# A change to a kernel

A Trainium2 kernel in Tile. Each change is traced through the code before it is run; then its result is given, and at the end why.

## The inputs

From the reference program:

~~~python
D_MODEL = 1024
BATCH = 1
SEQ = 1024
DEPTH = 1
DEC_BATCH = 8
DEC_SEQ = 16
PAST_LEN = 512
CHUNK = 64
EPS = 1e-6
SSD_HEADS = 16
SSD_HEAD_DIM = 64
D_SSM = SSD_HEADS * SSD_HEAD_DIM
SSD_GROUPS = 2
D_STATE = 128
CONV_W = 4
D_CONV = D_SSM + 2 * SSD_GROUPS * D_STATE
FOX_HEADS = 8
FOX_HEAD_DIM = 64
D_FOX = FOX_HEADS * FOX_HEAD_DIM
Q_BLOCK = 128
D_MIX = D_SSM + D_FOX
SPLIT_SIZES = (D_SSM, D_CONV, SSD_HEADS, D_FOX, D_FOX, D_FOX, FOX_HEADS)
D_IN_PROJ = sum(SPLIT_SIZES)
D_FF = 4 * D_MODEL
kernel_name = "hybrid_ssd_fox_streaming_step"
_first_inputs = setup_inputs
_narrow_inputs = setup_inputs
~~~

The reference program's inputs, by name, type and shape:

~~~text
x_prompt: float32 [1, 1024, 1024]
x_sample: float32 [8, 16, 1024]
cache_k: float32 [1, 8, 512, 8, 64]
cache_v: float32 [1, 8, 512, 8, 64]
cache_logf: float32 [1, 8, 512, 8]
state_ssm: float32 [1, 8, 16, 64, 128]
state_conv: float32 [1, 8, 3, 1536]
norm1_w: float32 [1, 1024]
w_in: float32 [1, 1024, 4120]
conv_w: float32 [1, 4, 1536]
conv_b: float32 [1, 1536]
dt_bias: float32 [1, 16]
A_log: float32 [1, 16]
D_skip: float32 [1, 16]
ssd_norm_w: float32 [1, 1024]
f_bias: float32 [1, 8]
q_norm_w: float32 [1, 64]
k_norm_w: float32 [1, 64]
w_out: float32 [1, 1536, 1024]
norm2_w: float32 [1, 1024]
w_up: float32 [1, 1024, 4096]
w_down: float32 [1, 4096, 1024]
~~~

## The kernel

This version passes the check below. Parts that the changes do not touch are left out, as marked.

~~~python
from contextlib import contextmanager
import concourse.bass as bass
import concourse.tile as tile
from concourse import mybir
F32 = mybir.dt.float32
F32R = mybir.dt.float32r
I32 = mybir.dt.int32
AF = mybir.ActivationFunctionType
ALU = mybir.AluOpType
AX = mybir.AxisListType
PSUM = bass.MemoryType.PSUM
DRAM = bass.MemoryType.DRAM
P = 128
D_MODEL = 1024
SEQ = 1024
NB = 8
TS = 16
PAST = 512
T = SEQ + NB * TS
NT = T // P
NTP = SEQ // P
TB = 384
NTB = T // TB
KD = D_MODEL // P
HS = 16
HF = 8
DF = 4096
EPS = 1e-6
NEG = -1e30
class Trunk:
    def __init__(self, nc, tc, I, O):
        self.nc, self.tc, self.I, self.O = nc, tc, I, O
        self.n = 0
    def pool(self, name, bufs=1, side="left", space=None):
        kw = dict(name=name, bufs=bufs, reuse_waits="tile")
        if space is not None:
            kw["space"] = space
        else:
            kw["side"] = side
        g = self.tc.tile_pool(**kw)
        return g
    def t(self, pool, shape, dt, tag, bufs=None):
        self.n += 1
        kw = {} if bufs is None else {"bufs": bufs}
        return pool.tile(shape, dt, tag=tag, name=f"{tag}_{self.n}", **kw)
    def psum(self, tag):
        return self.t(self.pp[tag], [P, 512], F32, tag)
    def small(self):
        i = self.iu
        self.iu = (i + 1) % (4 * len(self.pu))
        return self.pu[i % len(self.pu)][:, (i // len(self.pu)) * P:(i // len(self.pu) + 1) * P]
    @contextmanager
    def later(self, by=1000000):
        self.tc.cur_priority += by
        try:
            yield
        finally:
            self.tc.cur_priority -= by
    def rsqrt(self, pool, v, out, n):
        nc = self.nc
        ti = self.t(pool, [P, n], I32, "rs_i")
        y = self.t(pool, [P, n], F32, "rs_y")
        a = self.t(pool, [P, n], F32, "rs_a")
        xh = self.t(pool, [P, n], F32, "rs_x")
        nc.vector.tensor_scalar(ti, v.bitcast(I32), 1, None, op0=ALU.logical_shift_right)
        nc.vector.tensor_scalar(y.bitcast(I32), ti, -1.0, float(0x5F3759DF), op0=ALU.mult, op1=ALU.add)
        nc.vector.tensor_scalar(xh, v, -0.5, None, op0=ALU.mult)
        for it in range(3):
            nc.vector.tensor_tensor(a, y, y, op=ALU.mult)
            nc.vector.tensor_tensor(a, a, xh, op=ALU.mult)
            nc.vector.scalar_tensor_tensor(out if it == 2 else y, a, 1.5, y, op0=ALU.add, op1=ALU.mult)
    def split(self, src, n, raw_pool, pool, tag, bufs, lo="v"):
        nc = self.nc
        raw = self.t(raw_pool, [P, n], F32, "wraw")
        nc.sync.dma_start(raw, src)
        w = self.t(pool, [P, 2, n], F32R, tag, bufs)
        nc.scalar.activation(w[:, 0, :], raw, AF.Copy)
        eng = nc.vector if lo == "v" else nc.gpsimd
        eng.tensor_tensor(w[:, 1, :], raw, w[:, 0, :].bitcast(F32), op=ALU.subtract)
        return w
    def mm(self, out, lhsT, rhs, start, stop):
        self.nc.tensor.matmul(out, lhsT, rhs, start=start, stop=stop)
    def consts(self):
        nc, I = self.nc, self.I
        p = self.cp0
        c = self.c = {}
        ones = c["ones"] = self.t(p, [P, P], F32, "ones")
        nc.vector.memset(ones, 1.0)
        ident = c["ident"] = self.t(p, [P, P], F32, "ident")
        nc.gpsimd.affine_select(ident, ones, pattern=[[-1, P]], compare_op=ALU.is_equal,
                                fill=0.0, base=0, channel_multiplier=1)
        p = self.c2
        tri = c["tri"] = self.t(p, [P, P], F32, "tri")
        nc.gpsimd.affine_select(tri, ones, pattern=[[1, P]], compare_op=ALU.is_ge,
                                fill=0.0, base=0, channel_multiplier=-1)
        sl = c["sl"] = self.t(p, [P, P], F32, "sl")
        nc.gpsimd.affine_select(sl, ones, pattern=[[-1, P]], compare_op=ALU.is_gt,
                                fill=0.0, base=0, channel_multiplier=1)
        bon = c["bon"] = self.t(self.cp, [P, P], F32, "bon")
        nc.gpsimd.affine_select(bon, ones, pattern=[[-TS, NB], [0, TS]], compare_op=ALU.is_ge,
                                fill=0.0, base=0, channel_multiplier=1)
        nc.gpsimd.affine_select(bon, bon, pattern=[[TS, NB], [0, TS]], compare_op=ALU.is_ge,
                                fill=0.0, base=TS - 1, channel_multiplier=-1)
        btri = c["btri"] = self.t(p, [P, P], F32, "btri")
        nc.gpsimd.affine_select(btri, bon, pattern=[[1, P]], compare_op=ALU.is_ge,
                                fill=0.0, base=0, channel_multiplier=-1)
        self.w1 = self.t(self.c2, [P, KD], F32, "w1")
        nc.sync.dma_start(self.w1, I["n1w"])
    def load_x(self, tb, pr):
        nc, I = self.nc, self.I
        xh = self.t(self.xp, [P, 2, KD, TB], F32R, f"xh{tb}")
        self.xh.append(xh)
        for kp in range(KD // 2):
            x = self.t(pr, [P, 2, TB], F32, "x", 3)
            nc.sync.dma_start(x, I["xT"][tb, :, 2 * kp:2 * kp + 2, :])
            for j in range(2):
                k = 2 * kp + j
                nc.scalar.activation(xh[:, 0, k, :], x[:, j, :], AF.Copy, scale=self.w1[:, k:k + 1])
                nc.vector.scalar_tensor_tensor(xh[:, 1, k, :], x[:, j, :], self.w1[:, k:k + 1],
                                               xh[:, 0, k, :].bitcast(F32), op0=ALU.mult, op1=ALU.subtract)
            with self.later(300):
                nc.scalar.activation(x, x, AF.Square)
                if kp == 0:
                    acc = self.t(pr, [P, TB], F32, "sqacc", 1)
                    nc.vector.tensor_tensor(acc, x[:, 0, :], x[:, 1, :], op=ALU.add)
                else:
                    nc.vector.tensor_tensor(acc, acc, x[:, 0, :], op=ALU.add)
                    nc.vector.tensor_tensor(acc, acc, x[:, 1, :], op=ALU.add)
            yield
        ps = self.psum("t")
        for j in range(3):
            self.mm(ps[:, j:j + 1], acc[:, j * P:(j + 1) * P], self.c["ones"][:, 0:1], True, True)
        v = self.t(pr, [P, 3], F32, "ssum", 2)
        nc.vector.tensor_scalar(v, ps[:, 0:3], 1.0 / D_MODEL, EPS, op0=ALU.mult, op1=ALU.add)
# ... lines 135 to 138 left out
    def bcast_tok(self, pool, r, out):
        nc = self.nc
        ps = self.psum("t")
        for j in range(3):
            dg = self.t(pool, [P, P], F32, "diag", 2)
            nc.vector.tensor_scalar(dg, self.c["ident"], r[:, j:j + 1], None, op0=ALU.mult)
            self.mm(ps[:, j * P:(j + 1) * P], self.c["ones"], dg, True, True)
        nc.scalar.activation(out, ps[:, :TB], AF.Copy)
    def qkv(self):
        nc, I, O, c = self.nc, self.I, self.O, self.c
# ... lines 149 to 214 left out
                                nc.tensor.transpose(ps[:, j * P:(j + 1) * P], qkv[:, i0 + j, w * P:(w + 1) * P], c["ident"])
# ... lines 216 to 235 left out
                nc.tensor.transpose(ps[:, 0:P], qkv[:, NT - 1, 0:P], c["ident"])
                nc.tensor.transpose(ps[:, P:2 * P], qkv[:, NT - 1, P:2 * P], c["ident"])
# ... lines 238 to 240 left out
    def gates(self):
        nc, I, O, c = self.nc, self.I, self.O, self.c
        with self.pool("g1", 1) as p:
            N = NT * 24
# ... lines 245 to 269 left out
        nc, I, c = self.nc, self.I, self.c
        cp, dp = self.cp, self.dp
# ... lines 272 to 301 left out
            nc.tensor.transpose(pt[:, 0:P], fl(acs)[:, 0:128], c["ident"])
            nc.tensor.transpose(pt[0:HS, P:2 * P], fl(acs)[:, 128:144], c["ident"])
# ... lines 304 to 323 left out
            nc.tensor.transpose(pt[0:64, 0:P], fl(self.cF), c["ident"])
            nc.tensor.transpose(pt[0:HF, P:2 * P], cn, c["ident"])
# ... lines 326 to 346 left out
                nc.tensor.transpose(pt[0:64, j * P:(j + 1) * P], nk[:, j, :], c["ident"])
# ... lines 348 to 351 left out
        nc, I, O, c = self.nc, self.I, self.O, self.c
        dp = self.dp
        wp, wr, p = self.wp, self.wr, self.dtmp
        for cb in order:
# ... lines 356 to 414 left out
    def fox_prompt(self):
        nc, c = self.nc, self.c
        p = self.fsp
        if True:
            for g in range(4):
# ... lines 420 to 429 left out
                for i in range(NTP):
                    W = (i + 1) * P
# ... lines 432 to 437 left out
                    for h in range(2):
                        D = self.t(p, [P, SEQ], F32, "D", 5)
# ... lines 440 to 458 left out
                        else:
                            nc.scalar.activation(D[:, :W], D[:, :W], AF.Copy, scale=sl)
                        pt = self.t(p, [P, SEQ], F32, "pt", 3)
                        for a in range(np_):
                            lo, hi = a * 512, min(W, a * 512 + 512)
                            ps = self.psum("t")
                            for j in range(lo, hi, P):
                                nc.tensor.transpose(ps[:, j - lo:j - lo + P], D[:, j:j + P], c["ident"])
                            if h == 0:
                                nc.scalar.activation(pt[:, lo:hi], ps[:, :hi - lo], AF.Copy)
                            else:
                                nc.vector.tensor_copy(pt[:, lo:hi], ps[:, :hi - lo])
                        pts.append(pt)
                    o = (i % 4) * P
                    for j in range(i + 1):
                        for h in range(2):
                            self.mm(po[64 * h:64 * h + 64, o:o + P], v[:, j, 64 * h:64 * h + 64],
                                    pts[h][:, j * P:(j + 1) * P], j == 0, j == i)
                    if i % 4 == 3:
                        st = self.t(p, [P, 2, 512], F32R, "st", 1)
                        nc.scalar.activation(st[:, 0, :], po, AF.Copy)
                        nc.vector.tensor_tensor(st[:, 1, :], po, st[:, 0, :].bitcast(F32), op=ALU.subtract)
                        nc.sync.dma_start(self.mFd[g][:, :, (i - 3) * P:(i + 1) * P], st.bitcast(F32))
                    yield 0.7 * (i + 1)
    def fox_sample(self):
        nc, I, c = self.nc, self.I, self.c
        p = self.fsp
        if True:
            qb = self.t(p, [P, 4, NB, 32], F32, "qb", 1)
            nc.gpsimd.memset(qb, 0.0)
            q4 = self.qTs.rearrange("p g (b t) -> p g b t", t=TS)
            nc.vector.tensor_copy(qb[0:64, :, :, 0:TS], q4[0:64])
# ... lines 491 to 494 left out
            mk0 = self.t(p, [TS, TS], F32, "mk0", 1)
            nc.gpsimd.memset(mk0, 0.0)
            nc.gpsimd.affine_select(mk0, mk0, pattern=[[-1, TS]], compare_op=ALU.is_ge, fill=NEG, base=0, channel_multiplier=1)
            mkd = self.t(self.dp, [TS, TS], F32, "mkd")
            nc.sync.dma_start(mkd, mk0)
            for h in range(HF):
                sl = slice(h * TS, (h + 1) * TS)
                nc.sync.dma_start(cq[sl, :], self.cnTd[0, h].rearrange("(b t) -> t b", t=TS))
                nc.sync.dma_start(nbn[sl].rearrange("p b t -> p (b t)"), self.cnTd[1, h].partition_broadcast(TS))
                nc.sync.dma_start(mk[sl, :], mkd)
            psn = self.psum("s")
            for b in range(NB):
                for g in range(4):
                    self.mm(psn[32 * g:32 * g + 32, b * TS:(b + 1) * TS], qb[:, g, b, :],
                            self.kTs[:, g, b * TS:(b + 1) * TS], True, True)
            ln = self.t(p, [P, NB, TS], F32, "ln", 1)
            nc.vector.tensor_tensor(nbn, nbn, cq.unsqueeze(2).to_broadcast([P, NB, TS]), op=ALU.add)
# ... lines 512 to 514 left out
            for b in range(NB):
# ... lines 516 to 521 left out
                D = self.t(p, [P, PAST + P], F32, "D")
                for h in range(HF):
                    nc.sync.dma_start(D[h * TS:(h + 1) * TS, 0:PAST], self.nckTd[b * HF + h].partition_broadcast(TS))
                nc.gpsimd.memset(D[:, PAST:], 0.0)
                ps = self.psum("s")
                for g in range(4):
                    self.mm(ps[32 * g:32 * g + 32, :], qb[:, g, b, :], kt[g], True, True)
                sm = self.t(p, [P, 8], F32, "sm")
                nc.vector.tensor_scalar(D[:, 0:PAST], D[:, 0:PAST], cq[:, b:b + 1], None, op0=ALU.add)
                nc.vector.tensor_tensor_reduce(D[:, 0:PAST], ps, D[:, 0:PAST], 1.0, -3.4e38,
                                               op0=ALU.add, op1=ALU.max, accum_out=sm[:, 0:1])
                nc.vector.tensor_reduce(sm[:, 1:2], ln[:, b, :], axis=AX.X, op=ALU.max)
                nc.vector.tensor_reduce(sm[:, 2:3], sm[:, 0:2], axis=AX.X, op=ALU.max, negate=True)
                nc.scalar.activation(D[:, 0:PAST], D[:, 0:PAST], AF.Exp, bias=sm[:, 2:3], accum_out=sm[:, 3:4])
                dn = D[:, PAST + b * TS:PAST + (b + 1) * TS]
                nc.scalar.activation(dn, ln[:, b, :], AF.Exp, bias=sm[:, 2:3], accum_out=sm[:, 4:5])
                nc.vector.tensor_tensor(sm[:, 5:6], sm[:, 3:4], sm[:, 4:5], op=ALU.add)
                nc.vector.reciprocal(sm[:, 5:6], sm[:, 5:6])
                nc.vector.tensor_scalar(D, D, sm[:, 5:6], None, op0=ALU.mult)
                pt = self.t(p, [P, 5, P], F32, "pt")
                ps = self.psum("t")
                for j in range(4):
                    nc.tensor.transpose(ps[:, j * P:(j + 1) * P], D[:, j * P:(j + 1) * P], c["ident"])
                nc.scalar.activation(pt[:, 0:4, :].rearrange("p a b -> p (a b)"), ps, AF.Copy)
                ps = self.small()
                nc.tensor.transpose(ps, D[:, PAST:], c["ident"])
                nc.vector.tensor_copy(pt[:, 4, :], ps)
                po = self.small()
                for j in range(5):
                    for g in range(4):
                        rhs = v[j][:, g * P:(g + 1) * P] if j < 4 else self.vs[:, g, :]
                        self.mm(po[32 * g:32 * g + 32, :], pt[:, j, 32 * g:32 * g + 32], rhs, j == 0, j == 4)
                ot = self.t(p, [P, P], F32, "ot")
                nc.vector.tensor_copy(ot, po)
                ps = self.small()
                nc.tensor.transpose(ps, ot, c["ident"])
                p4 = ps.rearrange("p (g x) -> p g x", x=32)
                nc.vector.tensor_copy(oS[0:64, :, b * TS:(b + 1) * TS], p4[0:64, :, 0:TS])
                nc.vector.tensor_copy(oS[64:128, :, b * TS:(b + 1) * TS], p4[64:128, :, TS:32])
                yield 3.4
            for g in range(4):
                st = self.t(p, [P, 2, P], F32R, "st", 2)
                nc.scalar.activation(st[:, 0], oS[:, g], AF.Copy)
                nc.vector.tensor_tensor(st[:, 1], oS[:, g], st[:, 0].bitcast(F32), op=ALU.subtract)
                nc.sync.dma_start(self.mFd[g][:, :, SEQ:T], st.bitcast(F32))
            yield 0.1
    def ssd_load(self, g, ch, sx, nb):
        nc, p = self.nc, self.sp
        acsT = self.acsTd.rearrange("(c h) t -> c h t", h=HS)
        M = self.t(p, [P, 8, P], F32, "M", 3)
        nc.sync.dma_start(M, acsT[ch, 8 * g:8 * g + 8, :].partition_broadcast(P))
        bt = self.t(p, [P, P], F32, "bt", 3)
        nc.sync.dma_start(bt, self.bcD[g][ch])
        ct = self.t(p, [P, P], F32, "ct" + sx, nb)
        nc.sync.dma_start(ct, self.bcD[2 + g][ch])
        x = self.t(p, [P, 4, P], F32, "x", 3)
        nc.sync.dma_start(x, self.xD[g][ch].rearrange("b p t -> p b t"))
        E = self.t(p, [P, 4, P], F32, "E" + sx, nb)
        a2 = acsT[ch, 8 * g:8 * g + 8, :].rearrange("(j e) t -> e j t", e=2)
        for e in range(2):
            nc.sync.dma_start(E[64 * e:64 * e + 64], a2[e].partition_broadcast(64))
        return M, bt, ct, x, E
    def ssd_diag(self, g, ch, sx, nb):
        nc, c, p = self.nc, self.c, self.sp
        smp = ch == NTP
        M, bt, ct, x, E = self.ssd_load(g, ch, sx, nb)
        nc.gpsimd.affine_select(M, M, pattern=[[0, 8], [1, P]], compare_op=ALU.is_ge, fill=NEG, base=0, channel_multiplier=-1)
        if smp:
            M4 = M.rearrange("p h (b t) -> p h b t", t=TS)
            nc.gpsimd.affine_select(M4, M4, pattern=[[0, 8], [-TS, NB], [0, TS]], compare_op=ALU.is_ge, fill=NEG,
                                    base=0, channel_multiplier=1)
        for h in range(8):
            nc.scalar.activation(M[:, h, :], M[:, h, :], AF.Exp, bias=self.nacs[:, ch, 8 * g + h:8 * g + h + 1])
        nc.scalar.activation(E, E, AF.Exp)
        ps = self.small()
        self.mm(ps, bt, ct, True, True)
        cb = self.t(p, [P, P], F32, "cb", 2)
        nc.scalar.activation(cb, ps, AF.Copy)
        ps = self.small()
        nc.tensor.transpose(ps, bt, c["ident"])
        bk = self.t(p, [P, P], F32, "bk" + sx, nb)
        nc.scalar.activation(bk, ps, AF.Copy)
        nc.vector.tensor_tensor(M, M, cb.unsqueeze(1).to_broadcast([P, 8, P]), op=ALU.mult)
        ps = self.psum("t")
        for j in range(4):
            nc.tensor.transpose(ps[:, j * P:(j + 1) * P], x[:, j, :], c["ident"])
        xd = self.t(p, [P, 8, 64], F32, "xd", 2)
        nc.vector.tensor_tensor(xd, ps.rearrange("p (h d) -> p h d", d=64),
                                self.dt[:, ch, 8 * g:8 * g + 8].unsqueeze(2).to_broadcast([P, 8, 64]), op=ALU.mult)
        xt = self.t(p, [P, 8, 64], F32, "xt" + sx, nb)
        nc.gpsimd.tensor_tensor(xt, xd, self.tail[:, ch, 8 * g:8 * g + 8].unsqueeze(2).to_broadcast([P, 8, 64]), op=ALU.mult)
        pd = self.psum("o")
        for j in range(4):
            for e in range(2):
                h = 2 * j + e
                self.mm(pd[64 * e:64 * e + 64, j * P:(j + 1) * P], xd[:, h, :], M[:, h, :], True, True)
        y = self.t(p, [P, 4, P], F32, "y" + sx, 1 if smp else 3)
        pd4 = pd.rearrange("p (a b) -> p a b", b=P)
        for j in range(4):
            nc.vector.scalar_tensor_tensor(y[:, j, :], x[:, j, :], self.dsk[:, 4 * g + j:4 * g + j + 1], pd4[:, j, :],
                                           op0=ALU.mult, op1=ALU.add)
        return y, ct, E, bk, xt.rearrange("p h d -> p (h d)")
    def ssd(self, g, ch, st):
        nc, O, p = self.nc, self.O, self.sp
        y, ct, E, bk, xt = self.ssd_diag(g, ch, "", 2)
        if ch > 0:
            po = self.psum("s")
            for j in range(4):
                self.mm(po[:, j * P:(j + 1) * P], st[0][:, j * P:(j + 1) * P], ct, True, True)
            nc.vector.tensor_tensor(E, po.rearrange("p (a b) -> p a b", b=P), E, op=ALU.mult)
            nc.vector.tensor_tensor(y, y, E, op=ALU.add)
        pn = self.psum("t")
        self.mm(pn, bk, xt, True, True)
        sn = self.t(p, [P, 512], F32, f"st{g}", 2)
        if ch == 0:
            nc.vector.tensor_copy(sn, pn)
        else:
            nc.gpsimd.tensor_tensor(sn.rearrange("p (h d) -> p h d", d=64), st[0].rearrange("p (h d) -> p h d", d=64),
                                    self.dec[:, ch, 8 * g:8 * g + 8].unsqueeze(2).to_broadcast([P, 8, 64]), op=ALU.mult)
            nc.vector.tensor_tensor(sn, pn, sn, op=ALU.add)
        st[0] = sn
        if ch == NTP - 1:
            nc.sync.dma_start(O["pssm"][:, g * 512:(g + 1) * 512], sn)
        return y
    def ssd_sample(self):
        nc, I, O, c, p = self.nc, self.I, self.O, self.c, self.sp
        gs = []
        for g in range(2):
            gs.append(self.ssd_diag(g, NTP, f"s{g}", 1))
            yield
        self.ysmp = [a[0] for a in gs]
        for b in range(NB):
            ts = slice(b * TS, (b + 1) * TS)
            for g in range(2):
                y, ct, E, bk, xt = gs[g]
                sb = self.t(p, [P, 512], F32, "sb", 2)
                nc.sync.dma_start(sb, I["ssT"][b, :, g * 512:(g + 1) * 512])
                po = self.small()
                for j in range(4):
                    self.mm(po[:, j * TS:(j + 1) * TS], sb[:, j * P:(j + 1) * P], ct[:, ts], True, True)
                nc.vector.tensor_tensor(E[:, :, ts], po[:, 0:4 * TS].rearrange("p (a b) -> p a b", b=TS), E[:, :, ts], op=ALU.mult)
                nc.vector.tensor_tensor(y[:, :, ts], y[:, :, ts], E[:, :, ts], op=ALU.add)
                bkb = self.t(p, [P, P], F32, "bkb", 2)
                nc.gpsimd.tensor_scalar(bkb, bk, c["bon"][:, b * TS:b * TS + 1], 1.0, op0=ALU.mult, op1=ALU.mult)
                pn = self.psum("t")
                self.mm(pn, bkb, xt, True, True)
                s8 = sb.rearrange("p (h d) -> p h d", d=64)
                nc.gpsimd.tensor_tensor(s8, s8, self.decs[:, b, 8 * g:8 * g + 8].unsqueeze(2).to_broadcast([P, 8, 64]), op=ALU.mult)
                nc.vector.tensor_tensor(sb, pn, sb, op=ALU.add)
                nc.scalar.dma_start(O["sssm"][b, :, g * 512:(g + 1) * 512], sb)
                yield
    def mix_ssd(self, ch, ys):
        nc = self.nc
        p = self.mtp
        tb, o = ch // 3, (ch % 3) * P
        if o == 0:
            self.mx.append([self.t(self.mxp, [P, 2, 4, TB], F32R, "mx", 3) for g in range(2)])
        sqs = []
        for g in range(2):
            y = ys[g]
            z = self.t(p, [P, 4, P], F32, "z", 2)
            nc.sync.dma_start(z, self.zD[g][ch].rearrange("j p t -> p j t"))
            nc.vector.tensor_tensor(y, y, z, op=ALU.mult)
            nc.scalar.activation(z, y, AF.Square)
            sqs.append(self.t(p, [P, P], F32, "sq", 2))
            nc.vector.tensor_reduce(sqs[g], z.rearrange("p j t -> p t j"), axis=AX.X, op=ALU.add)
        ps = self.small()
        for g in range(2):
            self.mm(ps[:, g:g + 1], sqs[g], self.c["ones"][:, 0:1], True, True)
        v = self.t(p, [P, 2], F32, "v", 2)
        rv = self.t(p, [P, 2], F32, "rv", 2)
        nc.vector.tensor_scalar(v, ps[:, 0:2], 0.25 / 512, EPS, op0=ALU.mult, op1=ALU.add)
        self.rsqrt(p, v, rv, 2)
        for g in range(2):
            ps = self.small()
            y, mx = ys[g], self.mx[tb][g]
            dg = self.t(p, [P, P], F32, "diag", 1)
            nc.vector.tensor_scalar(dg, self.c["ident"], rv[:, g:g + 1], None, op0=ALU.mult)
            self.mm(ps, self.c["ones"], dg, True, True)
            for j in range(4):
                nc.vector.scalar_tensor_tensor(y[:, j, :], y[:, j, :], self.snw[:, 4 * g + j:4 * g + j + 1],
                                               ps, op0=ALU.mult, op1=ALU.mult)
            nc.scalar.activation(mx[:, 0, :, o:o + P], y, AF.Copy)
            nc.vector.tensor_tensor(mx[:, 1, :, o:o + P], y, mx[:, 0, :, o:o + P].bitcast(F32), op=ALU.subtract)
    def out_fox(self, tb):
        nc = self.nc
        p = self.fop
        mx = []
        for k in range(4):
            mx.append(self.t(p, [P, 2, TB], F32R, "mf", 4))
            nc.sync.dma_start(mx[k].bitcast(F32), self.mFd[k][:, :, tb * TB:(tb + 1) * TB])
        for m in range(KD):
            w = self.split(self.I["wof"][m], 512, self.wr3, self.wp3, "w", 4, "g")
            xx = self.t(p, [P, TB], F32, "xx", 2)
            nc.sync.dma_start(xx, self.I["xT"][tb, :, m, :])
            ps = self.psum("d")
            for k in range(4):
                o = k * P
                self.mm(ps[:, :TB], w[:, 0, o:o + P], mx[k][:, 0, :], k == 0, False)
                self.mm(ps[:, :TB], w[:, 0, o:o + P], mx[k][:, 1, :], False, False)
                self.mm(ps[:, :TB], w[:, 1, o:o + P], mx[k][:, 0, :], False, k == 3)
            nc.vector.tensor_tensor(xx, ps[:, :TB], xx, op=ALU.add)
            nc.scalar.dma_start(self.x2d[tb][:, m, :], xx)
    def out_ssd(self, tb):
        nc = self.nc
        nc.sync.dma_start(self.x2[tb], self.x2d[tb])
        for m in range(KD):
            ws = [self.split(self.I["wos"][m, :, i * 512:(i + 1) * 512], 512, self.wr3, self.wp3, "w", 4, "g")
                  for i in range(2)]
            ps = self.psum("d")
            for k in range(8):
                w, o = ws[k // 4], (k % 4) * P
# ... lines 734 to 740 left out
    def norm2_block(self, tb, m):
# ... lines 742 to 744 left out
        w = self.w2[:, m:m + 1]
        nc.scalar.activation(xw[:, 0, m, :], x, AF.Copy, scale=w)
        nc.vector.scalar_tensor_tensor(xw[:, 1, m, :], x, w, xw[:, 0, m, :].bitcast(F32), op0=ALU.mult, op1=ALU.subtract)
        if m == 0:
            nc.scalar.activation(acc, x, AF.Square)
        else:
            sq = self.t(p, [P, TB], F32, "n2s", 1)
            nc.scalar.activation(sq, x, AF.Square)
            nc.vector.tensor_tensor(acc, acc, sq, op=ALU.add)
        if m == KD - 1:
            ps = self.psum("t")
            for j in range(3):
                self.mm(ps[:, j:j + 1], acc[:, j * P:(j + 1) * P], self.c["ones"][:, 0:1], True, True)
            v = self.t(p, [P, 3], F32, "n2v", 2)
            rv = self.t(p, [P, 3], F32, "n2r", 2)
# ... lines 760 to 762 left out
    def mlp(self):
        nc, I, O = self.nc, self.I, self.O
        NG = DF // 512
        wp, wr = self.wp3, self.wr3
        with self.pool("mh", 6) as hp, self.pool("mt", 2) as p:
            hid = {}
            def up(f):
                ws = [self.split(I["wu"][f, :, i * 512:(i + 1) * 512], 512, wr, wp, "w", 4) for i in range(2)]
                h = hid[f] = self.t(hp, [P, 2, T], F32R, "h")
                for tb in range(NTB):
                    ps = self.psum("d")
                    xw = self.xw[tb]
                    for k in range(KD):
# ... lines 776 to 783 left out
                    nc.vector.scalar_tensor_tensor(r, r, 0.0, r, op0=ALU.max, op1=ALU.mult)
                    nc.scalar.activation(h[:, 0, ts], r, AF.Copy)
                    nc.gpsimd.tensor_tensor(h[:, 1, ts], r, h[:, 0, ts].bitcast(F32), op=ALU.subtract)
            def down(g):
                for m in range(KD):
                    w = self.split(I["wd"][g, :, m * 512:(m + 1) * 512], 512, wr, wp, "w", 4)
                    for tb in range(NTB):
                        ts = slice(tb * TB, (tb + 1) * TB)
                        ps = self.psum("s")
                        for k in range(4):
                            o = k * P
# ... lines 795 to 806 left out
            for g in range(NG):
# ... lines 808 to 811 left out
                if g + 1 < NG:
                    up(4 * g + 6)
                    up(4 * g + 7)
    def weave(self, dense, chain):
        for _ in chain:
            pass
        with self.later():
            for _ in dense:
                pass
    def build(self):
        nc, tc, I, O = self.nc, self.tc, self.I, self.O
        from contextlib import ExitStack
        from itertools import chain
        with ExitStack() as es:
            self.cp0 = es.enter_context(self.pool("const0"))
            c1 = ExitStack()
            self.cp = cp = c1.enter_context(self.pool("const1", 1, "right"))
            self.dp = dp = es.enter_context(self.tc.tile_pool(name="dram", bufs=1, space=DRAM))
            pb = es.enter_context(self.pool("psb", 2, space=PSUM))
            s12 = ExitStack()
            pc = s12.enter_context(self.pool("psc", 2, space=PSUM))
            self.pp = {"d": pb, "t": pb, "s": pc, "o": pc}
            ld = lambda pl, nm, shape, src: (lambda t: (nc.sync.dma_start(t, src), t)[1])(self.t(pl, shape, F32, nm))
            self.rstd1 = self.t(cp, [P, NT], F32, "rstd1")
            self.dt = self.t(cp, [P, NT, HS], F32, "dt")
            self.lf = self.t(cp, [P, NT, HF], F32, "lf")
            self.acs = self.t(cp, [P, NT, HS], F32, "acs")
            self.nacs = self.t(cp, [P, NT, HS], F32, "nacs")
            self.tail = self.t(cp, [P, NT, HS], F32, "tail")
            self.dec = self.t(cp, [P, NTP, HS], F32, "dec")
            self.decs = self.t(cp, [P, NB, HS], F32, "decs")
            self.cF = self.t(cp, [P, NTP, HF], F32, "cF")
            self.dsk = ld(cp, "dsk", [P, 8], I["dsk"])
            self.snw = ld(cp, "snw", [P, 8], I["snw"])
            nc.vector.tensor_scalar(self.snw, self.snw, 0.5, None, op0=ALU.mult)
            self.w2 = self.t(self.cp0, [P, KD], F32, "w2")
            nc.sync.dma_start(self.w2, I["n2w"])
            self.qTs = self.t(cp, [P, 4, P], F32, "qTs")
            self.kTs = self.t(cp, [P, 4, P], F32, "kTs")
            self.vs = self.t(cp, [P, 4, P], F32, "vs")
            self.xD = [self.t(dp, [NT, 4, P, P], F32, f"xD{g}") for g in range(2)]
            self.zD = [self.t(dp, [NT, 4, P, P], F32, f"zD{g}") for g in range(2)]
            self.bcD = [self.t(dp, [NT, P, P], F32, f"bcD{g}") for g in range(4)]
            self.x2d = [self.t(dp, [P, KD, TB], F32, f"x2d{tb}") for tb in range(NTB)]
            self.mFd = [self.t(dp, [P, 2, T], F32, f"mFd{g}") for g in range(4)]
            xs = ExitStack()
            self.xp = xs.enter_context(self.pool("xh", 1, "right"))
            self.r1b = self.t(self.xp, [P, T], F32, "r1b")
            self.c2 = self.xp
            self.consts()
            self.dtf = self.t(self.c2, [P, NT, 24], F32, "dtf")
            self.bias24 = self.t(self.c2, [P, 24], F32, "bias24")
            nc.sync.dma_start(self.bias24, I["bias24"].partition_broadcast(P))
            self.qkv()
            self.scans()
            ws = ExitStack()
            self.wp = ws.enter_context(self.pool("wc", 4, "right"))
            self.wr = ws.enter_context(self.pool("wcr", 3, "right"))
            self.dz = ws.enter_context(self.pool("dz", 1, "right"))
            with self.pool("dx", 1, "right") as self.dtmp, self.pool("fx", 2) as self.fsp:
                self.cwh = ld(self.dtmp, "cwh", [P, 12, 4], I["cw"])
                self.cbh = ld(self.dtmp, "cbh", [P, 12], I["cb"])
                self.cprev = ld(self.dtmp, "cprev", [P, 12, NB, 3], I["sconv"])
                nc.vector.tensor_scalar(self.cwh, self.cwh, 0.5, None, op0=ALU.mult)
                nc.vector.tensor_scalar(self.cbh, self.cbh, 0.5, None, op0=ALU.mult)
                self.pcv = self.t(self.dtmp, [P, 12, 3], F32, "pcv")
                self.scv = self.t(self.dtmp, [P, 12, NB, 3], F32, "scv")
                self.weave(self.dense_in([16, 17, 18, 19] + list(range(8, 16))), self.fox_prompt())
                nc.sync.dma_start(O["pconv"], self.pcv)
                nc.sync.dma_start(O["sconv_o"], self.scv)
            s12.close()
            s3 = ExitStack()
            pc = s3.enter_context(self.pool("ps1", 1, space=PSUM))
            self.pp = {"d": pb, "t": pb, "s": pc, "o": pc}
            self.pu, self.iu = [self.t(pc, [P, 512], F32, f"u{i}") for i in range(2)], 0
            x2s, p3 = ExitStack(), ExitStack()
            self.wp3 = x2s.enter_context(self.pool("w", 4))
            self.wr3 = x2s.enter_context(self.pool("wr", 3))
            self.fop = p3.enter_context(self.pool("fo", 2))
            self.fsp = p3.enter_context(self.pool("fs", 2))
            with self.later():
                for _ in self.dense_in(range(8)):
                    pass
            ws.close()
            xs.close()
            ws = ExitStack()
            self.mxp = ws.enter_context(self.pool("mx", 1, "right"))
            self.sp = p3.enter_context(self.pool("ssd", 2))
            self.mtp = p3.enter_context(self.pool("mt", 1))
            self.mx = []
            fs, smp = self.fox_sample(), self.ssd_sample()
            st = [[None], [None]]
            for ch in range(NTP):
                next(fs, None)
                next(fs, None)
                ys = [self.ssd(g, ch, st[g]) for g in range(2)]
                self.mix_ssd(ch, ys)
                for _ in range(3):
                    next(smp, None)
                if ch == NTP - 2:
                    for _ in chain(fs, smp):
                        pass
                    self.mix_ssd(NTP, self.ysmp)
            with self.later():
                for tb in range(NTB):
                    self.out_fox(tb)
            p3.close()
            x2p = x2s.enter_context(self.pool("x2", 1))
            self.n2p = x2p
            self.n2a = [self.t(x2p, [P, TB], F32, f"n2a{tb}") for tb in range(NTB)]
            self.x2 = [self.t(x2p, [P, KD, TB], F32, f"x2{tb}") for tb in range(NTB)]
            xwp = x2s.enter_context(self.pool("xw", 1))
            self.xw = [self.t(xwp, [P, 2, KD, TB], F32R, f"xw{tb}") for tb in range(NTB)]
            self.r2b = self.t(xwp, [P, T], F32, "r2b")
            with self.later():
                for tb in range(NTB):
                    self.out_ssd(tb)
            ws.close()
            c1.close()
            s3.close()
            with self.pool("psm", 2, space=PSUM) as pc:
                self.pp = {"d": pb, "s": pc}
                self.mlp()
            x2s.close()
def layout(inp):
    import numpy as np
# ... lines 938 to 942 left out
    oz, oc, od, oq, ok, ov, of = 0, 1024, 2560, 2576, 3088, 3600, 4112
    gs = []
    for i in range(4):
# ... lines 946 to 948 left out
        m = np.concatenate(cols, 1)
        gs.append(m.reshape(KD, P, -1).transpose(1, 0, 2).reshape(P, -1))
    a["wq0"] = gs[0]
    a["wq"] = np.stack(gs[1:])
    ch = w[:, :2560].reshape(KD, P, 20, P).transpose(2, 1, 0, 3)
    a["wch"] = ch.reshape(20, P, KD * P)
    a["n1w"] = g["norm1_w"][0].reshape(KD, P).T
    a["qkw"] = np.stack([g["q_norm_w"][0], g["k_norm_w"][0]])
# ... lines 957 to 962 left out
    a["alog"] = g["A_log"][0]
    a["clf"] = g["cache_logf"][0].reshape(NB, 4, P, HF).transpose(2, 1, 0, 3).reshape(P, 4, NB * HF)
    a["ckT"] = g["cache_k"][0].reshape(NB, PAST, 4, P).transpose(0, 3, 2, 1)
    a["cv"] = g["cache_v"][0].reshape(NB, 4, P, 512).transpose(0, 2, 1, 3)
    a["ssT"] = g["state_ssm"][0].reshape(NB, 1024, P).transpose(0, 2, 1)
    a["sconv"] = g["state_conv"][0].reshape(NB, 3, 12, P).transpose(3, 2, 0, 1)
    a["cw"] = g["conv_w"][0].reshape(4, 12, P).transpose(2, 1, 0)
    a["cb"] = g["conv_b"][0].reshape(12, P).T
    a["dsk"] = np.repeat(g["D_skip"][0], 64).reshape(8, P).T
    a["snw"] = g["ssd_norm_w"][0].reshape(8, P).T
    a["bias24"] = np.concatenate([g["dt_bias"][0], g["f_bias"][0]])
    return {k: np.ascontiguousarray(v) for k, v in a.items()}
OUTS = {"yT": (D_MODEL, T), "kx": (NT, P, 512), "vx": (NT, P, 512), "lf": (P, NT, HF), "pssm": (P, 1024),
        "sssm": (NB, P, 1024), "pconv": (P, 12, 3), "sconv_o": (P, 12, NB, 3)}
def kernel(**inputs):
# ... lines 978 to 982 left out
    I = {k: nc.dram_tensor("in_" + k, v.shape, mybir.dt.from_np(v.dtype), kind="ExternalInput").ap()
         for k, v in arrays.items()}
    O = {k: nc.dram_tensor("out_" + k, s, F32, kind="ExternalOutput").ap() for k, s in OUTS.items()}
    with tile.TileContext(nc, schedule_with_timeline_sim=True) as tc:
        Trunk(nc, tc, I, O).build()
    res = _run(nc, [{"in_" + k: v for k, v in arrays.items()}], core_ids=[0]).results[0]
    r = {k: res["out_" + k] for k in OUTS}
    y = r["yT"].T
    k = r["kx"].reshape(T, HF, 64)
    v = r["vx"].reshape(T, HF, 64)
    lf = r["lf"].transpose(1, 0, 2).reshape(T, HF)
    c = np.ascontiguousarray
    return (c(y[:SEQ]).reshape(1, SEQ, D_MODEL), c(y[SEQ:]).reshape(NB, TS, D_MODEL),
            c(k[:SEQ]).reshape(1, 1, SEQ, HF, 64), c(v[:SEQ]).reshape(1, 1, SEQ, HF, 64),
            c(lf[:SEQ]).reshape(1, 1, SEQ, HF),
            c(r["pssm"].T).reshape(1, 1, HS, 64, P),
            c(r["pconv"].transpose(2, 1, 0)).reshape(1, 1, 3, 12 * P),
            c(k[SEQ:]).reshape(1, NB, TS, HF, 64), c(v[SEQ:]).reshape(1, NB, TS, HF, 64),
            c(lf[SEQ:]).reshape(1, NB, TS, HF),
            c(r["sssm"].transpose(0, 2, 1)).reshape(1, NB, HS, 64, P),
            c(r["sconv_o"].transpose(2, 3, 1, 0)).reshape(1, NB, 3, 12 * P))
~~~

## The check

Each version is built for the chip and then run in the instruction-level simulator with its race detector on. The run must end, and the outputs must be finite and agree with the reference within bounds. A version can fail by a data race, a semaphore race, a deadlock, NaN or inf, wrong values, a read of memory that it has not written, or a refusal by the build. The simulator fills memory that was never written with NaN and refuses most reads of bytes that still belong to an earlier tile. Tile gives a tile its slot at its first write; tiles of one tag take their slots in the order in which the code first writes them, while other ready work may be reordered; a deadlock over slots is found when the kernel is built.

## Change 1, to the kernel above

~~~diff
--- before.py
+++ after.py
@@ -45,10 +45,10 @@
         return pool.tile(shape, dt, tag=tag, name=f"{tag}_{self.n}", **kw)
     def psum(self, tag):
         return self.t(self.pp[tag], [P, 512], F32, tag)
-    def small(self):
-        i = self.iu
-        self.iu = (i + 1) % (4 * len(self.pu))
-        return self.pu[i % len(self.pu)][:, (i // len(self.pu)) * P:(i // len(self.pu) + 1) * P]
+    def small(self, use):
+        L = self.pu[use]
+        L.append(L.pop(0))
+        return L[-1]
     @contextmanager
     def later(self, by=1000000):
         self.tc.cur_priority += by
@@ -543,17 +543,17 @@
                 for j in range(4):
                     nc.tensor.transpose(ps[:, j * P:(j + 1) * P], D[:, j * P:(j + 1) * P], c["ident"])
                 nc.scalar.activation(pt[:, 0:4, :].rearrange("p a b -> p (a b)"), ps, AF.Copy)
-                ps = self.small()
+                ps = self.small("fs")
                 nc.tensor.transpose(ps, D[:, PAST:], c["ident"])
                 nc.vector.tensor_copy(pt[:, 4, :], ps)
-                po = self.small()
+                po = self.small("fs")
                 for j in range(5):
                     for g in range(4):
                         rhs = v[j][:, g * P:(g + 1) * P] if j < 4 else self.vs[:, g, :]
                         self.mm(po[32 * g:32 * g + 32, :], pt[:, j, 32 * g:32 * g + 32], rhs, j == 0, j == 4)
                 ot = self.t(p, [P, P], F32, "ot")
                 nc.vector.tensor_copy(ot, po)
-                ps = self.small()
+                ps = self.small("fs")
                 nc.tensor.transpose(ps, ot, c["ident"])
                 p4 = ps.rearrange("p (g x) -> p g x", x=32)
                 nc.vector.tensor_copy(oS[0:64, :, b * TS:(b + 1) * TS], p4[0:64, :, 0:TS])
@@ -593,11 +593,11 @@
         for h in range(8):
             nc.scalar.activation(M[:, h, :], M[:, h, :], AF.Exp, bias=self.nacs[:, ch, 8 * g + h:8 * g + h + 1])
         nc.scalar.activation(E, E, AF.Exp)
-        ps = self.small()
+        ps = self.small("cb")
         self.mm(ps, bt, ct, True, True)
         cb = self.t(p, [P, P], F32, "cb", 2)
         nc.scalar.activation(cb, ps, AF.Copy)
-        ps = self.small()
+        ps = self.small("cb")
         nc.tensor.transpose(ps, bt, c["ident"])
         bk = self.t(p, [P, P], F32, "bk" + sx, nb)
         nc.scalar.activation(bk, ps, AF.Copy)
@@ -656,7 +656,7 @@
                 y, ct, E, bk, xt = gs[g]
                 sb = self.t(p, [P, 512], F32, "sb", 2)
                 nc.sync.dma_start(sb, I["ssT"][b, :, g * 512:(g + 1) * 512])
-                po = self.small()
+                po = self.small("smp")
                 for j in range(4):
                     self.mm(po[:, j * TS:(j + 1) * TS], sb[:, j * P:(j + 1) * P], ct[:, ts], True, True)
                 nc.vector.tensor_tensor(E[:, :, ts], po[:, 0:4 * TS].rearrange("p (a b) -> p a b", b=TS), E[:, :, ts], op=ALU.mult)
@@ -685,7 +685,7 @@
             nc.scalar.activation(z, y, AF.Square)
             sqs.append(self.t(p, [P, P], F32, "sq", 2))
             nc.vector.tensor_reduce(sqs[g], z.rearrange("p j t -> p t j"), axis=AX.X, op=ALU.add)
-        ps = self.small()
+        ps = self.small("mix")
         for g in range(2):
             self.mm(ps[:, g:g + 1], sqs[g], self.c["ones"][:, 0:1], True, True)
         v = self.t(p, [P, 2], F32, "v", 2)
@@ -693,7 +693,7 @@
         nc.vector.tensor_scalar(v, ps[:, 0:2], 0.25 / 512, EPS, op0=ALU.mult, op1=ALU.add)
         self.rsqrt(p, v, rv, 2)
         for g in range(2):
-            ps = self.small()
+            ps = self.small("mix")
             y, mx = ys[g], self.mx[tb][g]
             dg = self.t(p, [P, P], F32, "diag", 1)
             nc.vector.tensor_scalar(dg, self.c["ident"], rv[:, g:g + 1], None, op0=ALU.mult)
@@ -883,7 +883,8 @@
             s3 = ExitStack()
             pc = s3.enter_context(self.pool("ps1", 1, space=PSUM))
             self.pp = {"d": pb, "t": pb, "s": pc, "o": pc}
-            self.pu, self.iu = [self.t(pc, [P, 512], F32, f"u{i}") for i in range(2)], 0
+            pu = [self.t(pc, [P, 512], F32, f"u{i}")[:, j * P:(j + 1) * P] for i in range(2) for j in range(4)]
+            self.pu = {"cb": pu[0:4], "mix": pu[4:6], "fs": pu[6:7], "smp": pu[7:8]}
             x2s, p3 = ExitStack(), ExitStack()
             self.wp3 = x2s.enter_context(self.pool("w", 4))
             self.wr3 = x2s.enter_context(self.pool("wr", 3))
~~~

### Trace

1. The hunks in diff order.
 - `small`: takes a `use` key, rotates a list `self.pu[use]` and returns the entry just moved to the end. The counter `self.iu` goes.
 - `fox_sample`: three calls become `small("fs")`, holding `ps`, `po`, `ps` of shape [128,128].
 - `ssd_diag`: two calls become `small("cb")`, for the `bt`/`ct` product and the transpose of `bt`.
 - `ssd_sample`: one call becomes `small("smp")`.
 - `mix_ssd`: one call plus one per `g` become `small("mix")`.
 - `build`: `self.pu` changes from a list of two tiles to a dictionary over eight slices, built by a comprehension over `i` in 0..1 and `j` in 0..3, tags `u0` and `u1` in pool `ps1`.

2. Names and shapes. Every printed call of `small` now carries a key, and the four keys exist in `self.pu`. Each slice is `j * P:(j + 1) * P`, so 128 columns by 128 partitions, as before. `self.iu` has no other printed user. The rotation runs `L.append(L.pop(0))` and returns `L[-1]`: a list of four gives entries 0, 1, 2, 3, 0; a list of one gives its only entry each time. This part is well formed.

3. Does one region for `fs` break an accumulation? In program order the chain for sample `b` is transpose into the region, `tensor_copy(pt[:, 4, :], ps)`, twenty matmuls, `tensor_copy(ot, po)`, transpose, two copies to `oS`. Each write follows the read of the preceding value, and these are tracked accesses of one tile. The twenty matmuls use `j == 0` as start on four separate 32-partition quadrants, and no other `small` write stands between them in the code. The single region costs overlap; the values are not disturbed by this rotation.

4. Which tiles back the regions? The old line called `self.t(pc, [P, 512], F32, f"u{i}")` once per `i`: two tiles, one per tag, sliced later. The new line is
 `[self.t(pc, [P, 512], F32, f"u{i}")[:, j * P:(j + 1) * P] for i in range(2) for j in range(4)]`.
 The call of `self.t` stands inside the element expression, so it is evaluated for every pair (i, j): eight calls. `self.t` increments `self.n` and calls `pool.tile(...)` anew each time, so these are eight distinct tiles: four of tag `u0`, four of tag `u1`. Each is sliced at a different quarter of its own [128,512] extent.

5. How many slots do they have? `pc = s3.enter_context(self.pool("ps1", 1, space=PSUM))` sets bufs to 1, and `self.t` passes no `bufs` here. So tag `u0` has one slot for `pu[0]`..`pu[3]`, and tag `u1` one slot for `pu[4]`..`pu[7]`. Space is not exceeded: `psb` holds `d` and `t` with two slots each (4 banks), `ps1` holds `s`, `o`, `u0`, `u1` with one each (4 banks), 8 banks in all, which matches the eight banks the Trainium skill's PSUM page gives. The build therefore is not stopped by bank count; the question moves to slot waits.

6. When may the `u0` slot pass from `pu[0]` to `pu[1]`? A tile takes the slot at its first write and gives it up after all its accessors. Calls on `"cb"` are two per `ssd_diag`. Run them in code order:
 - ch 0, g 0: product into `pu[0]`, transpose into `pu[1]`.
 - ch 0, g 1: `pu[2]`, `pu[3]`.
 - after ch 0, `next(smp, None)` three times: sample g 0 uses `pu[0]`, `pu[1]`; sample g 1 uses `pu[2]`, `pu[3]`.
 - ch 1, g 0: `pu[0]`, `pu[1]` again; the pattern repeats with period four through ch 7, g 0.
 So the last accessors of `pu[0]` are the product and its `nc.scalar.activation(cb, ps, AF.Copy)` at ch 7, g 0. `pu[1]`, first written at ch 0, g 0, waits for those.

7. Could the scheduler reorder all uses of `pu[0]` ahead of the first write of `pu[1]`? Each use needs a `bt` tile: `bt = self.t(p, [P, P], F32, "bt", 3)`, three slots. Allocation order of `bt` is ch0 g0, ch0 g1, sample g0, sample g1, ch1 g0. The fourth, sample g1, needs the slot of an earlier one.
 - `bt` of ch0 g0 is read by `nc.tensor.transpose(ps, bt, c["ident"])` into `pu[1]`, so it is not released while `pu[1]` has no slot.
 - `bt` of ch0 g1 is read into `pu[2]` and `pu[3]`, also without a slot.
 - `bt` of sample g0 is read by its transpose into `pu[1]`, likewise waiting.
 None of the three is freed. The `bt` of ch1 g0 is first written after that of sample g1, since tiles of one tag are first written in code order. So `pu[0]`'s use at ch 1, g 0 cannot run.

8. The cycle closes: `pu[1]`'s first write waits for the release of `pu[0]`; that release waits for the use at ch1 g0 and later; that use waits for a `bt` slot; that slot waits for the transpose into `pu[1]`. No line breaks the ring, and reordering cannot, because each edge is a slot or a data dependency.

9. Tag `u1` in short. In `mix_ssd` the three calls cycle two `mix` entries over nine calls of the function, while `fs` (`pu[6]`) and `smp` (`pu[7]`) are each used across every sample `b`. The code's first `small("fs")` is in the first `next(fs)` advances, ahead of `mix`. `pu[6]` then holds the slot until sample 7, whichever tile of the tag comes next. That is a second source of stalls: `mix_ssd` of ch 0 needs `pu[4]`, and ch 0's `y`, of tag `y` with three slots, is held until `mix_ssd` reads it.

10. Would a value, NaN or stale-read fault come first? Each access names its own tile and waits for its slot, so no access runs on another tile's bytes. A slot deadlock is found when the kernel is built, before any value exists. Left-out lines of `fox_sample` and others do not touch the `bt` or `u0` chain. The `u0` ring is certain on every schedule and ranks above the `u1` stall; the forecast is a deadlock over PSUM slots reported by the build.

Verdict before the run: it deadlocks (chance of passing: 3 in 100).

### Result

The version deadlocked.

~~~text
DeadlockException: Deadlock detected!
Tile D_1114_6975 (needed by I-6984, InstMemset from kernel.py::525) is waiting for a slot of tag 'D' of pool 'fs' (bufs=2); all of that tag's slots are held by D_1035_6599, D_1049_6674.
Tile cv_1047_6668 (needed by I-6672, InstDMACopy from kernel.py::521) is waiting for a slot of tag 'cv' of pool 'fs' (bufs=6); all of that tag's slots are held by cv_1031_6591, cv_1032_6592, cv_1033_6593, cv_1034_6594, cv_1045_6666, cv_1046_6667.
Tile kt_1122_7036 (needed by I-7040, InstDMACopy from kernel.py::518) is waiting for a slot of tag 'kt' of pool 'fs' (bufs=6); all of that tag's slots are held by kt_1106_6959, kt_1107_6960, kt_1108_6961, kt_1109_6962, kt_1120_7034, kt_1121_7035.
Tile u0_842_5287 (needed by I-6315, InstMatmult from kernel.py::601) is waiting for a slot of tag 'u0' of pool 'ps1' (bufs=1); all of that tag's slots are held by u0_841_5286.
Tile bt_1013_6514 (needed by I-6515, InstDMACopy from kernel.py::574) is waiting for a slot of tag 'bt' of pool 'ssd' (bufs=3); all of that tag's slots are held by bt_1001_6458, bt_959_6291, bt_973_6348.
Tile M_1055_6733 (needed by I-6734, InstDMACopy from kernel.py::572) is waiting for a slot of tag 'M' of pool 'ssd' (bufs=3); all of that tag's slots are held by M_1000_6456, M_1012_6512, M_972_6346.
Tile ct_1072_6802 (needed by I-6803, InstDMACopy from kernel.py::576) is waiting for a slot of tag 'ct' of pool 'ssd' (bufs=2); all of that tag's slots are held by ct_1057_6737, ct_974_6350.
Tile x_1058_6739 (needed by I-6740, InstDMACopy from kernel.py::578) is waiting for a slot of tag 'x' of pool 'ssd' (bufs=3); all of that tag's slots are held by x_1003_6462, x_1015_6518, x_975_6352.
Tile sb_1100_6929 (needed by I-6930, InstDMACopy from kernel.py::658) is waiting for a slot of tag 'sb' of pool 'ssd' (bufs=2); all of that tag's slots are held by sb_1024_6568, sb_1097_6914.
[cut]
~~~

## Trying a fix

Steps 4 to 8 found this: `u0_842_5287`, needed by the transpose at line 601, waits for the only slot, held by `u0_841_5286`; the three held `bt` slots close the ring. The message is cut. The repair can allocate once per `i` and slice afterwards.

~~~diff
--- before.py
+++ after.py
@@ -884,5 +884,6 @@
             pc = s3.enter_context(self.pool("ps1", 1, space=PSUM))
             self.pp = {"d": pb, "t": pb, "s": pc, "o": pc}
-            pu = [self.t(pc, [P, 512], F32, f"u{i}")[:, j * P:(j + 1) * P] for i in range(2) for j in range(4)]
+            pt = [self.t(pc, [P, 512], F32, f"u{i}") for i in range(2)]
+            pu = [u[:, j * P:(j + 1) * P] for u in pt for j in range(4)]
             self.pu = {"cb": pu[0:4], "mix": pu[4:6], "fs": pu[6:7], "smp": pu[7:8]}
             x2s, p3 = ExitStack(), ExitStack()
~~~

Each of tags u0 and u1 now has one tile in its one slot, so no region waits for another's release, and ps1 stays at four banks. The keyed rotation remains. The new risk is that fs, smp and mix share bank u1: a start matmul issued inside the five-step fs accumulation would clear its bits. Queue order in code order should prevent that, and the original shared banks too, so a pass is likely. Chance of passing: 87 in 100.

The patched version passed the check.

The run confirms that one tile per `i` removes the slot ring; the patched version was not run on a chip. The patch cures the fault and gives up no keyed region. The pass shows right values under this schedule only. No printed line needs the same repair.

## Why change 1 failed

The rule, stated with the check, is that a tile takes its slot at its first write and that tiles of one tag are first written in code order; the slot passes on only after the last use of the tile that holds it. Before the change, `self.t` ran once per `i` and the two stored tiles were sliced later, so all four quarters of a bank belonged to one tile and none waited for another's slot.

On a chip. The build stops while the instructions are being ordered, so no program exists and nothing reaches a chip.

The trace in hindsight. The forecast was right. Step 4 decided it by seeing that the call sits inside the comprehension, and steps 6 to 8 hold: they closed the ring over tags `u0` and `bt`. Recounted: eight tiles, eight banks, 36 "cb" calls with `pu[0]` last used at chunk 7, g 0, and nine calls of `mix_ssd`. Step 10 rested partly on unseen lines with "Left-out lines of `fox_sample` and others do not touch". The second fault of step 9, on `u1`, does not appear in the printed part of the message, which is cut; in the patched version `u1` has one tile, so no wait between tiles of that tag can arise.

To carry over. When a change moves a tile-making call into a comprehension, count how often the call runs against the tag's `bufs`. Then check whether a tile kept for later reuse holds the slot that an earlier use of its sibling needs.
